# A change to a kernel

A Trainium2 kernel in raw Bass. Each change is traced through the code before it is run; then its result is given, and at the end why.

## The inputs

From the reference program:

~~~python
D_MODEL = 1024
BATCH = 1
SEQ = 512
DEPTH = 1
HEAD_DIM = 64
NSA_HEADS = 8
NSA_GROUPS = 2
NSA_REP = NSA_HEADS // NSA_GROUPS
CMP_BLOCK = 32
CMP_STRIDE = 16
CMP_HIDDEN = 256
SEL_BLOCK = 64
SEL_TOPK = 16
NSA_WINDOW = 512
NSA_QBLOCK = 128
SWA_HEADS = 8
SWA_KV_HEADS = 2
SWA_REP = SWA_HEADS // SWA_KV_HEADS
SWA_WINDOW = 128
SWA_QBLOCK = 128
D_FF = 4 * D_MODEL
NUM_BUCKETS = 32
MAX_DISTANCE = 1024
N_BIAS_HEADS = NSA_HEADS + SWA_HEADS
RMS_EPS = 1e-6
NSA_Q_DIM = NSA_HEADS * HEAD_DIM
NSA_KV_DIM = NSA_GROUPS * HEAD_DIM
SWA_Q_DIM = SWA_HEADS * HEAD_DIM
SWA_KV_DIM = SWA_KV_HEADS * HEAD_DIM
IN_SIZES = (NSA_Q_DIM,) + (NSA_KV_DIM,) * 6 + (3 * NSA_HEADS, SWA_Q_DIM, SWA_KV_DIM, SWA_KV_DIM, D_MODEL, D_MODEL)
IN_DIM = int(sum(IN_SIZES))
IN_OFFSETS = tuple(int(o) for o in np.cumsum(IN_SIZES)[:-1])
DEPTH_2 = 2
GRID_W = 64
CTX_LEN = 256
A_HEADS = D_MODEL // (2 * HEAD_DIM)
A_WIDTH = A_HEADS * 2 * HEAD_DIM
A_IN_WIDTH = 4 * A_WIDTH
B_KV_HEADS = 4
def setup_inputs(seed=0):
    out = dict(first_inputs(seed))
    for name, value in second_inputs(seed + 1).items():
        if name != "x":
            out[name + "_2"] = value
    return out
def setup_inputs(seed=0):
    import zlib
    import numpy as np
    out = dict(_drawn_inputs(seed))
    spreads = {}
    factors = {'attn_sinks': 8.0,
     'b_mod_2': 7.546,
     'norm_g_2': 7.92,
     'a_lambda_q1_2': 8.0,
     'a_lambda_k1_2': 200.0,
     'a_lambda_q2_2': 3.334,
     'a_lambda_k2_2': 2.982,
     'a_subln_g_2': 8.0,
     'b_sink_2': 8.0,
     'final_g_2': 20.784}
    for name, (base, spread) in spreads.items():
        noise = np.random.default_rng([zlib.crc32(name.encode()), seed]).standard_normal(out[name].shape)
        drawn = base * np.exp(spread * noise) if base else spread * noise
        out[name] = jnp.asarray(drawn.astype(out[name].dtype))
    for name, factor in factors.items():
        out[name] = (out[name] * factor).astype(out[name].dtype)
    return out
~~~

## The kernel

This version passes the check below. Parts that the changes do not touch are left out, as marked.

~~~python
from contextlib import ExitStack
import concourse.bass as bass
from concourse import mybir
F32 = mybir.dt.float32
F32R = mybir.dt.float32r
ALU = mybir.AluOpType
ACT = mybir.ActivationFunctionType
AX = mybir.AxisListType
P = 128
D = 1024
KT = D // P
S = 512
C = 256
SC = S + C
QT = S // P
HD = 64
REP = 4
NCMP = 31
HID = 256
EPS = 1e-6
SUB_EPS = 1e-5
LAM_INIT = 0.8 - 0.6
BIG = 1e30
GELU_C = 0.7978845608028654
RAW = 4
MRAW = 4
SPL = 2
BUCKETS = 32
TBL = 640
N_ATT = 25
N_G = 16
N_UP = 8
N_OUT = 8
N_MLP = 64
N_MOD = 48
N_A = 32
N_B = 20
U_ATT = 0
U_G = U_ATT + N_ATT
U_UP = U_G + N_G
U_OUT = U_UP + N_UP
U_MLP = U_OUT + N_OUT
U_A = U_MLP + N_MLP
U_AO = U_A + N_A
U_B = U_AO + N_OUT
U_BO = U_B + N_B
U_END = U_BO + N_OUT
G_MIX_PRE, G_MIX_POST, G_MLP_PRE, G_MLP_POST, G_A, G_B, G_FINAL = range(7)
SHUFFLE = [(i + 16) % 32 for i in range(32)]
def build(nc, t, out):
    base = 16512
    KB = 1024
    with ExitStack() as ctx:
        def at(name, kb, shape, dt=F32):
            return nc.alloc_sbuf_tensor_at(name, shape, dt, offset=base + int(kb * KB))
        def sem(name):
            return ctx.enter_context(nc.semaphore(name))
# ... lines 58 to 69 left out
        rstd = at("rstd", c0 + 4.5, [P, SC])
        sq = at("sq", c0 + 7.5, [P, 2, SC])
# ... lines 72 to 74 left out
        def sm(n):
            a = small[:, o_[0]:o_[0] + n]
            o_[0] += n
            return a
# ... lines 79 to 88 left out
        subs = sm(1)
# ... lines 90 to 98 left out
        zero = sm(1)
        tick = sm(3)
# ... lines 101 to 119 left out
        FW = 3 * 256 + 8
# ... lines 121 to 152 left out
        a_g = [at("a_g0", z + 54, [P, SC]), at("a_g1", z + 30, [P, SC])]
        a_vT = at("a_vT", z + 33, [P, SC])
        ropea = at("ropea", z + 36, [P, 3, S])
        a_sq = at("a_sq", z + 42, [P, SC])
        cos_t = at("cos_t", z + 57, [P, S])
        sin_t = at("sin_t", z + 59, [P, S])
        a_p = [[at(f"a_p{n}{m}", o, [P, SC]) for m, o in enumerate(os)]
               for n, os in enumerate(((z + 61, z + 64), (z + 67, z + 70), (z + 45, c0 + 9.5)))]
# ... lines 161 to 176 left out
        ps = ctx.enter_context(nc.psum_tensor("ps", [P, 8, 512], F32))
        def pair(n):
            return ps[:, 2 * n:2 * n + 2].rearrange("p b c -> p (b c)")
        dbias = nc.dram_tensor("dbias", [16, P, TBL], F32, kind="Internal").ap()
        gates = nc.dram_tensor("gates", [8, P, 2, S], F32, kind="Internal").ap()
# ... lines 182 to 196 left out
        PHASES = ["prep", "nsa", "up", "wout", "norm2", "mlp", "norm3", "heads", "ao", "norm4", "bqkv", "battn"]
        phase_end = sem("phase_end")
        def end_phase(eng, name):
            eng.drain().then_inc(phase_end, 1)
        def begin_after(eng, name):
            eng.wait_ge(phase_end, 3 * (PHASES.index(name) + 1))
        class Own:
            n = 0
        def done(ins):
            Own.n += 1
            ins.then_inc(v_self, 1)
        def settle(v):
            v.wait_ge(v_self, Own.n)
        def split_high(act, u, i=None, step=0):
            if u >= U_END and i is None:
                return
            v = lambda c: c if i is None else i * step + c
            assert step % RAW == 0
            act.wait_ge(raw_in[u % RAW], 16 * (u // RAW + 1) if i is None else i * (16 * step // RAW) + 16 * (u // RAW + 1))
            if u >= SPL:
                act.wait_ge(unit, v(u - SPL + 1))
            nc.scalar.activation(w_h[:, u % SPL], raw[:, u % RAW], ACT.Copy).then_inc(w_hi, 1)
        def load_unit(sp, u, src, i=None, step=0):
            if u >= RAW:
                sp.wait_ge(w_lo, u - RAW + 1 if i is None else i * step + (u - RAW + 1))
            sp.dma_start(raw[:, u % RAW], src).then_inc(raw_in[u % RAW], 16)
        def products(u, parts, k0=0, k1=KT, first=True, last=True):
            for k in range(k0, k1):
                for wi, w in ((0, w_h), (1, w_l)):
                    for o, xh, xl in parts:
                        mm = nc.tensor.matmul(o, w[:, u % SPL, k], xh(k), start=(first and k == k0 and wi == 0),
                                              stop=(last and k == k1 - 1 and wi == 1))
                    if wi == 0:
                        for o, xh, xl in parts:
                            mm = nc.tensor.matmul(o, w[:, u % SPL, k], xl(k), start=False, stop=False)
            return mm
        def split_ready(pe, u, i=None, step=0):
            pe.wait_ge(w_lo, u + 1 if i is None else i * step + (u + 1))
        def unit_done(eng, u, i=None, step=0):
            eng.wait_ge(unit, u + 1 if i is None else i * step + (u + 1))
        NORM_SEMS = ["src", "sq", "add", "mm", "ln", "r", "t", "hi", "lo"]
# ... lines 238 to 240 left out
            def __init__(self, **counts):
                self.base = dict(Norm.ends)
                for n in NORM_SEMS:
                    Norm.ends[n] += counts.get(n, 1 if n in ("mm", "ln", "r") else 8)
                self.src, self.sq, self.add, self.mm, self.ln, self.r, self.t, self.hi, self.lo = \
                    [Norm.sems[n] for n in NORM_SEMS]
            def wait(self, eng, name, count):
                eng.wait_ge(Norm.sems[name], self.base[name] + count)
        def square_tile(act, nm, k, src, n):
            if k >= 2:
                nm.wait(act, "add", k - 1)
            nc.scalar.activation(sq[:, k % 2, 0:n], src, ACT.Square).then_inc(nm.sq, 1)
        def add_square(v, nm, k, n):
            nm.wait(v, "sq", k + 1)
            if k == 0:
                nc.vector.tensor_copy(sqsum[:, 0:n], sq[:, 0, 0:n]).then_inc(nm.add, 1)
            else:
                nm.wait(v, "add", k)
                nc.vector.tensor_tensor(sqsum[:, 0:n], sqsum[:, 0:n], sq[:, k % 2, 0:n], ALU.add).then_inc(nm.add, 1)
        def sum_features(pe, nm, n, bank, added=KT):
            nm.wait(pe, "add", added)
            mm = nc.tensor.matmul(ps[:, bank, 0:min(n, S)], ones[:], sqsum[:, 0:min(n, S)], start=True, stop=True)
            if n > S:
                mm = nc.tensor.matmul(ps[:, bank + 1, 0:n - S], ones[:], sqsum[:, S:n], start=True, stop=True)
            mm.then_inc(nm.mm, 1)
        def make_rstd(act, nm, n, bank):
            nm.wait(act, "mm", 1)
            src = ps[:, bank:bank + 2].rearrange("p b c -> p (b c)")[:, 0:n]
            nc.scalar.activation(rstd[:, 0:n], src, ACT.Ln, bias=eps_t[:], scale=1.0 / D).then_inc(nm.ln, 1)
            nm.wait(act, "ln", 1)
            nc.scalar.activation(rstd[:, 0:n], rstd[:, 0:n], ACT.Exp, scale=-0.5).then_inc(nm.r, 1)
        none = dict(src=0, t=0, hi=0, lo=0)
        nm1 = Norm(src=0)
# ... lines 274 to 308 left out
        ha = {n: sem("ha_" + n) for n in
              ["q", "k", "v", "g", "gt", "rope", "ro", "vt", "ve", "s", "m", "e", "a", "t", "te", "pv", "sq", "st",
               "ln", "r", "o", "hi", "lo", "w", "c", "on"]}
        def wait_head(eng, name, head, per, k):
            i, c = head
            if i is not None:
                eng.wait_ge(ha[name], i * (2 * per) + (c * per + k))
            elif c * per + k > 0:
                eng.wait_ge(ha[name], c * per + k)
        def all_heads(eng, turn):
            turn((None, 0), True)
            with eng.Fori(0, 3) as i:
                turn((i, 1), True)
                turn((i, 2), True)
            turn((None, 7), False)
        hb = {n: sem("hb_" + n) for n in ["ev", "rope", "free", "gt", "vt", "ve"]}
        class Attn:
            def __init__(self, name, steps, slots, width, sbuf, ptbuf, sbn, finish):
                self.steps, self.slots, self.width, self.sb, self.pt, self.sbn, self.finish = \
                    steps, slots, width, sbuf, ptbuf, sbn, finish
                self.s, self.m, self.e, self.p, self.t, self.te, self.o, self.oh, self.ol, self.k = \
                    [sem(f"{name}_{n}") for n in ("s", "m", "e", "p", "t", "te", "o", "oh", "ol", "k")]
                self.tb = 2
                self.between_pe = self.between_act = self.between_dve = lambda eng, x: None
                self.blk = [sum(len(x["blocks"]) for x in steps[:n]) for n in range(len(steps) + 1)]
                self.grp = [sum(x["last"] for x in steps[:n]) for n in range(len(steps) + 1)]
            def sbank(self, m):
                if self.slots == 4:
                    return ps[:, m % 4]
                return pair(m % 2)
# ... lines 339 to 360 left out
            def turn(b):
                x = A.blk[n] + b
                if x >= A.tb:
                    pe.wait_ge(A.te, x - A.tb + 1)
                o, w = st["blocks"][b]
                for r in (0, 2, 1, 3):
                    y = r % 2 * 2 + r // 2
                    mm = nc.tensor.transpose(ps[0:w, 4 + x % A.tb, y * P:(y + 1) * P],
                                             A.sb[n % A.sbn][:, r, o:o + w], ident[:])
                mm.then_inc(A.t, 1)
# ... lines 371 to 392 left out
        def attn_pe(pe, A):
            attn_scores(pe, A, 0)
            attn_scores(pe, A, 1)
            for n in range(len(A.steps)):
                attn_scores(pe, A, n + 2, range(REP) if A.slots == 4 else (0, 1))
                attn_out(pe, A, n)
        def attn_act(act, A):
            def turned(n):
                st = A.steps[n]
                for b, (o, w) in enumerate(st["blocks"]):
                    x = A.blk[n] + b
                    act.wait_ge(A.t, x + 1)
                    if x >= 4:
                        need = x - 3
                        gd = sum(1 for s in range(len(A.steps)) if A.steps[s]["last"] and A.blk[s + 1] <= need)
                        if gd:
                            act.wait_ge(A.o, gd)
                        if need - gd:
                            act.wait_ge(A.k, need - gd)
                    nc.scalar.activation(A.pt[0:w, x % 4], ps[0:w, 4 + x % A.tb], ACT.Copy).then_inc(A.te, 1)
                    A.between_act(act, x)
            def finished(n):
                if A.steps[n]["last"]:
                    A.finish["act"](act, A, n, A.grp[n])
# ... lines 417 to 441 left out
        def fixn(A, n):
            return sum(1 for s in A.steps[:n] if s["sink"] is not None or s["clamp"])
        def attn_dve(v, A):
            def finished(n):
                if A.steps[n]["last"]:
                    A.finish["dve"](v, A, n, A.grp[n])
# ... lines 448 to 495 left out
        def two(x):
            return x.rearrange("p (r h) -> p r h", h=2)
        def by_head(x):
            return x.rearrange("p (h r) -> p r h", h=2)
        def o_view(x):
            return x.rearrange("p (r q) -> p r q", r=REP)
        def fin1_act(act, A, n, g):
            act.wait_ge(A.o, g + 1)
            h, l = A.steps[n]["dst"]
            nc.scalar.activation(h, o_view(ps[:, 6 + g % 2]), ACT.Copy).then_inc(A.oh, 1)
        def fin1_dve(v, A, n, g):
            h, l = A.steps[n]["dst"]
            v.wait_ge(A.oh, g + 1)
            nc.vector.tensor_tensor(l, o_view(ps[:, 6 + g % 2]), h.bitcast(F32), ALU.subtract).then_inc(A.ol, 1)
        def fin2_act(act, A, n, g):
            act.wait_ge(A.oh, g + 1)
            h, l, gg, tmp = A.steps[n]["dst"]
            nc.scalar.activation(h, tmp, ACT.Copy).then_inc(A.k2, 1)
        def fin2_dve(v, A, n, g):
            h, l, gg, tmp = A.steps[n]["dst"]
            v.wait_ge(A.o, g + 1)
            if g:
                v.wait_ge(A.k2, g)
                v.wait_ge(A.ol, g)
            nc.vector.scalar_tensor_tensor(out=tmp, in0=o_view(ps[:, 6 + g % 2]), scalar=0.5, in1=gg,
                                           op0=ALU.mult, op1=ALU.mult).then_inc(A.oh, 1)
            v.wait_ge(A.k2, g + 1)
            nc.vector.tensor_tensor(l, tmp, h.bitcast(F32), ALU.subtract).then_inc(A.ol, 1)
        def halves(h):
            return slice(h * HD, (h + 1) * HD)
# ... lines 526 to 588 left out
        def gate_tiles(pe, x):
            for y in (2 * x, 2 * x + 1):
                j, k = divmod(y, KT)
                u = U_G + j
                if k == 0:
                    split_ready(pe, u)
                    if j:
                        pe.wait_ge(g_tanh, j)
                mm = products(u, [(ps[:, 5], lambda k: x1h[:, k, :], lambda k: x1l[:, k, :])], k, k + 1,
                              first=(k == 0), last=(k == KT - 1))
                if k == KT - 1:
                    mm.then_inc(unit, 1)
        def gate_out(act, x):
            if x % 4 != 3:
                return
            j = x // 4
            unit_done(act, U_G + j)
            if j >= 3:
                act.wait_ge(g_out[j % 3], 16 * (j // 3))
            nc.scalar.activation(g_stage[:, j % 3, :], ps[:, 5], ACT.Tanh, scale=0.5).then_inc(g_tanh, 1)
            split_high(act, U_G + j + 2)
            act.wait_ge(g_tanh, j + 1)
            act.dma_start(gates[j // 2, :, j % 2, :], g_stage[:, j % 3, :]).then_inc(g_out[j % 3], 16)
# ... lines 612 to 616 left out
        def _(sp):
            for dst, name in ((ident[:], "ident"), (gains, "gains"), (bmod, "bmod"), (lamv[0:HD], "lamv"),
                              (subg, "subg"), (w2[:], "w2"), (pos[:], "pos"), (onehot[:], "onehot"),
                              (blhs[0:BUCKETS], "rel_bias"), (blhs[BUCKETS:34], "selrows"), (cmask[:], "cmask")):
                sp.dma_start(dst, t[name]).then_inc(const_in, 16)
            sp.dma_start(sinks, bass.AP(t["sinks"].tensor, 0, [[0, P], [1, 24]])).then_inc(const_in, 16)
            for u in range(RAW):
                load_unit(sp, u, t["w_att"][u])
            sp.wait_ge(brow_ok, 2)
            sp.dma_start(dbias, brow[:].unsqueeze(1).to_broadcast([16, P, TBL])).then_inc(dbias_in, 16)
            sp.wait_ge(dbias_in, 16)
            sp.dma_start(strip_n[:], bass.AP(dbias.tensor, 127, [[TBL - 1, P], [P * TBL, 8], [1, 512]])).then_inc(strips_in, 16)
            sp.dma_start(strip_s[:], bass.AP(dbias.tensor, 8 * P * TBL + 383, [[TBL - 1, P], [P * TBL, 8], [1, 256]])).then_inc(strips_in, 16)
            for u in range(RAW, N_ATT):
                load_unit(sp, u, t["w_att"][u])
# ... lines 632 to 670 left out
        def _(g):
            def low(u, i=None):
                g.wait_ge(w_hi, u + 1 if i is None else i * 4 + (u + 1))
                nc.gpsimd.tensor_tensor(w_l[:, u % SPL], raw[:, u % RAW], w_h[:, u % SPL].bitcast(F32),
                                        ALU.subtract).then_inc(w_lo, 1)
            head = U_END % 4
            for u in range(head):
                low(u)
            with g.Fori(0, (U_END - head) // 4) as i:
                for j in range(4):
                    low(head + j, i)
        CONSTS = 16 * 12
        @block.tensor
        def _(pe):
# ... lines 685 to 688 left out
            pe.wait_ge(boot, 3)
            nc.tensor.matmul(ps[:, 5, 0:2], ones[0:HD, :], lamp[0:HD, :], start=True, stop=True).then_inc(cvec, 1)
            sum_features(pe, nm1, S, 4)
            plain = [(lambda k: x1h[:, k, :], lambda k: x1l[:, k, :])]
# ... lines 693 to 712 left out
                    def fr(f, kv=kv, kk=kk):
                        return lambda k: bass.AP(f, kv * FW + kk * 8 + k, [[2 * FW, P], [256, 3], [8, 32]])
# ... lines 715 to 750 left out
            def out_products(n, u0, yh, yl, wide):
                with pe.Fori(0, 2) as i:
                    for j in range(4):
# ... lines 754 to 765 left out
                        else:
                            products(u0 + j, parts).then_inc(unit, 1)
            out_products(0, U_OUT, y1h, y1l, False)
            sum_features(pe, nm2a, S, 4, KT + 2)
# ... lines 770 to 799 left out
            def project(head, pos, n):
                i, c = head
                for x in range(pos, pos + n):
                    j, k = divmod(x, KT)
                    u = U_A + 4 * c + j
                    if k == 0:
                        split_ready(pe, u, i, 8)
                        wait_head(pe, "gqkv"[j], head, 1, 1 if j else 0)
                    if i is None and c == 0 and j == 0:
                        nm3b.wait(pe, "lo", k + 1)
                    mm = products(u, [(ps[:, 0], lambda k: x2h[:, k, 0:S], lambda k: x2l[:, k, 0:S]),
                                      (ps[:, 1, 0:C], lambda k: x2h[:, k, S:SC], lambda k: x2l[:, k, S:SC])],
                                  k, k + 1, first=(k == 0), last=(k == KT - 1))
                    if k == KT - 1:
                        mm.then_inc(unit, 1)
            def attend(head, more):
                i, c = head
                pos = [0]
                aq, ak = a_q[c % 2], a_k[c % 2]
                def dense(n):
                    if more:
                        project((i, c + 1), pos[0], n)
                        pos[0] += n
                def score(qt, m):
                    wait_head(pe, "m", head, 12, 2 * qt + m)
                    ms = slice(m * HD, (m + 1) * HD)
                    q = aq[ms, qt * P:(qt + 1) * P]
                    if qt < QT:
                        nc.tensor.matmul(ps[:, 2], q, ak[ms, 0:S], start=True, stop=True)
                        mm = nc.tensor.matmul(ps[:, 3, 0:C], q, ak[ms, S:SC], start=True, stop=True)
                    else:
                        mm = nc.tensor.matmul(ps[:, 2, 0:C], q, ak[ms, S:SC], start=True, stop=True)
                    mm.then_inc(ha["s"], 1)
                def turns(qt):
                    wait_head(pe, "a", head, 6, qt + 1)
                    if qt == 0:
                        wait_head(pe, "ve", head, 1, 1)
                    else:
                        wait_head(pe, "te", head, 6, qt)
                    for b in range(6 if qt < QT else 2):
                        mm = nc.tensor.transpose(ps[:, 4 + b // 4, (b % 4) * P:(b % 4 + 1) * P],
                                                 a_p[qt % 3][0][:, b * P:(b + 1) * P], ident[:])
                    mm.then_inc(ha["t"], 1)
                wait_head(pe, "ro", head, 2, 2)
                score(0, 0)
                dense(2)
                score(0, 1)
                dense(2)
                wait_head(pe, "v", head, 1, 1)
                wait_head(pe, "ln", head, 1, 0)
                for b in range(6):
                    mm = nc.tensor.transpose(ps[:, 4 + b // 4, (b % 4) * P:(b % 4 + 1) * P], a_vT[:, b * P:(b + 1) * P], ident[:])
                mm.then_inc(ha["vt"], 1)
                score(1, 0)
                dense(2)
                score(1, 1)
                dense(2)
                for qt, (n0, n1, n2) in enumerate(((1, 1, 1), (1, 1, 2), (1, 0, 2), (1, 1, 1))):
                    score(qt + 2, 0)
                    dense(n0)
                    score(qt + 2, 1)
                    dense(n1)
                    turns(qt)
                    dense(n2)
                turns(4)
                dense(1)
                wait_head(pe, "on", head, 1, 0)
                wait_head(pe, "te", head, 6, 4)
                for b in range(6):
                    mm = nc.tensor.matmul(ps[:, 6], a_v[:, b, :], a_pt[:, b, :], start=(b == 0), stop=(b == 5))
                dense(2)
                turns(5)
                dense(2)
                wait_head(pe, "te", head, 6, 6)
                for b in range(2):
                    mm = nc.tensor.matmul(ps[:, 7, 0:C], a_v[:, 4 + b, :], a_pt2[:, b, :], start=(b == 0), stop=(b == 1))
                mm.then_inc(ha["pv"], 1)
                dense(6)
                wait_head(pe, "sq", head, 1, 1)
                nc.tensor.matmul(ps[:, 4], ones[:], a_sq[:, 0:S], start=True, stop=True)
                nc.tensor.matmul(ps[:, 5, 0:C], ones[:], a_sq[:, S:SC], start=True, stop=True).then_inc(ha["st"], 1)
            project((None, 0), 0, 4 * KT)
            all_heads(pe, attend)
            end_phase(pe, "heads")
            begin_after(pe, "heads")
            out_products(1, U_AO, x2h, x2l, True)
            end_phase(pe, "ao")
            begin_after(pe, "ao")
            sum_features(pe, nm4, SC, 6)
            end_phase(pe, "norm4")
            for u in range(N_B):
                split_ready(pe, U_B + u)
                if u >= 2:
                    pe.wait_ge(hb["free"], u - 1)
                parts = [(ps[:, 2 * (u % 2)], lambda k: x2h[:, k, 0:S], lambda k: x2l[:, k, 0:S])]
                if 8 <= u < 12:
                    parts.append((ps[:, 2 * (u % 2) + 1, 0:C], lambda k: x2h[:, k, S:SC], lambda k: x2l[:, k, S:SC]))
                if u == 0:
                    for k in range(KT):
                        nm4.wait(pe, "lo", k + 1)
                        mm = products(U_B, parts, k, k + 1, first=(k == 0), last=(k == KT - 1))
                    mm.then_inc(unit, 1)
                else:
                    products(U_B + u, parts).then_inc(unit, 1)
                if u == 13:
                    for n in range(2):
                        if n:
                            pe.wait_ge(hb["ve"], 1)
                        for b in range(6):
                            mm = nc.tensor.transpose(ps[:, 4 + b // 4, (b % 4) * P:(b % 4 + 1) * P],
                                                     b_vT[:, n, b * P:(b + 1) * P], ident[:])
                        mm.then_inc(hb["vt"], 1)
# ... lines 912 to 919 left out
        def _(act):
            for h in range(2):
                hs = slice(h * KT // 2, (h + 1) * KT // 2)
                act.dma_start(xin[:, hs], t["xT"][:, hs]).then_inc(x_in[h], 16)
            for k in range(KT):
# ... lines 925 to 938 left out
            for u in range(N_ATT):
# ... lines 940 to 951 left out
                if u == 10:
                    act.wait_ge(gel_t, 1)
                    nc.scalar.activation(gl2[:], gl1[:], ACT.Tanh, scale=GELU_C).then_inc(th_a, 1)
                if u == 18:
                    nc.scalar.activation(vT[:, 3, :], ps[:, 0], ACT.Tanh, scale=0.5).then_inc(th_a, 1)
            end_phase(act, "prep")
            begin_after(act, "prep")
# ... lines 959 to 972 left out
            with act.Fori(0, 2) as i:
                for j in range(4):
# ... lines 975 to 978 left out
                    nm2a.wait(act, "add", i * 4 + (j + 1))
                    nc.scalar.activation(sq[:, j % 2, 0:S], ps[:, j % 2], ACT.Square).then_inc(wo_free[0], 1)
            make_rstd(act, nm2a, S, 4)
            end_phase(act, "wout")
# ... lines 983 to 985 left out
            act.wait_ge(crow_in, 16)
            nc.scalar.activation(ctanh[:], crow[:], ACT.Tanh, scale=0.5).then_inc(c_tanh, 1)
            for k in range(KT):
                nm2b.wait(act, "src", k + 1)
# ... lines 990 to 1021 left out
            def shifted(nm, l):
                for k in range(KT):
                    nm.wait(act, "t", k + 1)
                    for w, a, b in ((0, 0, S), (1, S, SC)):
                        ins = nc.scalar.activation(x2h[:, k, a:b], xn2[:, k % 2, a:b], ACT.Identity,
                                                   bias=mod[:, l * 24 + k, w:w + 1])
                    ins.then_inc(nm.hi, 1)
# ... lines 1029 to 1033 left out
            def take(head, j, ahead):
                i, c = head
                unit_done(act, U_A + 4 * c + j, i, 8)
                src = pair(0)[:, 0:SC]
                if j == 0:
                    nc.scalar.activation(a_q[c % 2][:], src, ACT.Copy, scale=-0.125).then_inc(ha["q"], 1)
                elif j == 1:
                    nc.scalar.activation(a_k[c % 2][:], src, ACT.Copy).then_inc(ha["k"], 1)
                elif j == 2:
                    nc.scalar.activation(a_vT[:], src, ACT.Copy).then_inc(ha["v"], 1)
                else:
                    nc.scalar.activation(a_g[c % 2][:], src, ACT.Tanh, scale=0.5).then_inc(ha["gt"], 1)
                if ahead:
                    split_high(act, U_A + 4 * c + j + 2, i, 8)
            def attend(head, more):
                i, c = head
                def exps(qt, m):
                    n = SC if qt < QT else C
                    cc = 2 * (qt % 3) + m
                    wait_head(act, "m", head, 12, 2 * qt + m + 1)
                    buf = a_p[qt % 3][m][:, 0:n]
                    nc.scalar.activation(buf, buf, ACT.Exp, bias=negm[:, cc:cc + 1], scale=-1.0,
                                         accum_out=sums[:, cc:cc + 1]).then_inc(ha["e"], 1)
                def turned(qt):
                    wait_head(act, "t", head, 6, qt + 1)
                    if qt < QT:
                        nc.scalar.activation(a_pt[:, :, qt * P:(qt + 1) * P],
                                             pair(2)[:, 0:SC].rearrange("p (b q) -> p b q", b=6), ACT.Copy).then_inc(ha["te"], 1)
                    else:
                        nc.scalar.activation(a_pt2[:, :, (qt - QT) * P:(qt - QT + 1) * P],
                                             pair(2)[:, 0:C].rearrange("p (b q) -> p b q", b=2), ACT.Copy).then_inc(ha["te"], 1)
                exps(0, 0)
                exps(0, 1)
                wait_head(act, "vt", head, 1, 1)
                nc.scalar.activation(a_v[:].rearrange("p b e -> p (b e)"), pair(2)[:, 0:SC], ACT.Copy).then_inc(ha["ve"], 1)
                exps(1, 0)
                exps(1, 1)
                if more:
                    take((i, c + 1), 0, True)
                for qt in range(6):
                    if qt < 4:
                        exps(qt + 2, 0)
                        if qt == 2 and more:
                            take((i, c + 1), 1, True)
                        exps(qt + 2, 1)
                    if qt == 5 and more:
                        take((i, c + 1), 2, True)
                    turned(qt)
                wait_head(act, "pv", head, 1, 1)
                wait_head(act, "on", head, 1, 0)
                nc.scalar.activation(a_sq[:], pair(3)[:, 0:SC], ACT.Square).then_inc(ha["sq"], 1)
                if more:
                    take((i, c + 1), 3, True)
                wait_head(act, "st", head, 1, 1)
                nc.scalar.activation(rstd[:], pair(2)[:, 0:SC], ACT.Ln, bias=seps_t[:], scale=1.0 / P).then_inc(ha["ln"], 1)
                wait_head(act, "ln", head, 1, 1)
                nc.scalar.activation(rstd[:], rstd[:], ACT.Exp, scale=-0.5).then_inc(ha["r"], 1)
            for j in range(4):
                take((None, 0), j, True)
            all_heads(act, attend)
            end_phase(act, "heads")
            begin_after(act, "heads")
            for k in range(KT):
                nc.scalar.activation(x2h[:, k, :], o2[:, k, :], ACT.Copy).then_inc(ha["hi"], 1)
            for j in range(N_OUT):
                unit_done(act, U_AO + j)
                split_high(act, U_AO + j + 2)
                act.wait_ge(wo_free[1], 2 + j + 1)
                square_tile(act, nm4, j, hc[:, j, :], SC)
            end_phase(act, "ao")
            begin_after(act, "ao")
# ... lines 1105 to 1110 left out
            for u in range(N_B):
# ... lines 1112 to 1114 left out
                if u < 8:
                    nc.scalar.activation(b_q[:, u, :], ps[:, 2 * b], ACT.Copy, scale=-0.125).then_inc(hb["free"], 1)
                elif u < 10:
                    nc.scalar.activation(b_k[:, u - 8, :], pair(b)[:, 0:SC], ACT.Copy).then_inc(hb["free"], 1)
                elif u < 12:
                    nc.scalar.activation(b_vT[:, u - 10, :], pair(b)[:, 0:SC], ACT.Copy).then_inc(hb["free"], 1)
                else:
                    nc.scalar.activation(b_g[:, u - 12, :], ps[:, 2 * b], ACT.Tanh, scale=0.5).then_inc(hb["gt"], 1)
                    if u == 14:
                        pass
# ... lines 1125 to 1137 left out
        def _(v):
# ... lines 1139 to 1150 left out
            lv = lamv[0:HD].rearrange("p (a b) -> p a b", b=2)
            nc.vector.tensor_tensor(lamp[0:HD], lv[:, :, 0], lv[:, :, 1], ALU.mult).then_inc(boot, 2)
            for k in range(KT // 2, KT):
                add_square(v, nm1, k, S)
# ... lines 1155 to 1160 left out
            def normed(nm, k, src, gain, dst_t, n):
                if k >= 2:
                    nm.wait(v, "lo", k - 1)
                nc.vector.scalar_tensor_tensor(out=dst_t(k), in0=src, scalar=gain, in1=rstd[:, 0:n],
                                               op0=ALU.mult, op1=ALU.mult).then_inc(nm.t, 1)
            def lowed(nm, k, dst_t, lo_dst, hi_src):
                nm.wait(v, "hi", k + 1)
                nc.vector.tensor_tensor(lo_dst(k), dst_t(k), hi_src(k).bitcast(F32), ALU.subtract).then_inc(nm.lo, 1)
            def norm_tiles(nm, src, gain, dst_t, lo_dst, hi_src, n):
                nm.wait(v, "r", 1)
                for k in range(KT):
                    normed(nm, k, src(k), gain(k), dst_t, n)
                    if k:
                        lowed(nm, k - 1, dst_t, lo_dst, hi_src)
                lowed(nm, KT - 1, dst_t, lo_dst, hi_src)
# ... lines 1176 to 1277 left out
            with v.Fori(0, 2) as i:
                for j in range(4):
                    v.wait_ge(wo_free[0], i * 4 + (j + 3))
                    nm2a.wait(v, "add", i * 4 + (j + 2))
                    nc.vector.tensor_tensor(sqsum[:, 0:S], sqsum[:, 0:S], sq[:, j % 2, 0:S], ALU.add).then_inc(nm2a.add, 1)
            nm2a.wait(v, "r", 1)
            end_phase(v, "wout")
            begin_after(v, "wout")
            v.wait_ge(x_in[0], 32)
            def post_norm(nmb, gain_row, n2):
                for k in range(KT):
                    done(nc.vector.scalar_tensor_tensor(out=f_t[:, k, :], in0=f_t[:, k, :], scalar=gains[:, gain_row, k:k + 1],
                                                        in1=rstd[:, 0:S], op0=ALU.mult, op1=ALU.mult))
                for k in range(KT):
                    settle(v)
                    nc.vector.tensor_tensor(hc[:, k, 0:S], hc[:, k, 0:S], f_t[:, k, :], ALU.add).then_inc(nmb.src, 1)
                    if k:
                        add_square(v, nmb, k - 1, n2)
                add_square(v, nmb, KT - 1, n2)
# ... lines 1297 to 1309 left out
            with v.Fori(0, 4) as i:
                for j in range(16):
# ... lines 1312 to 1323 left out
                    if j % 4 != 3:
# ... lines 1325 to 1327 left out
                        for w in range(2):
                            v.wait_ge(mod_mul, i * 24 + (2 * c + w + 2))
                            nc.vector.memset(tick[:, w:w + 1], 0.0)
                            nc.vector.tensor_tensor_reduce(
                                out=terms[:], in0=mraw[:, c % MRAW].rearrange("p k m -> p (k m)"), in1=crow[:, w, :],
                                scale=0.5, scalar=0.0, op0=ALU.mult, op1=ALU.add,
                                accum_out=mcol[:, c, w:w + 1]).then_inc(mod_mul, 1)
                v.wait_ge(mod_mul, i * 24 + 26)
                nc.vector.tensor_tensor(mod[:, bass.ds(i * 12, 12), :], mcol,
                                        bmod[:, bass.ds(i * 12, 12)].unsqueeze(2).to_broadcast([P, 12, 2]),
                                        ALU.add).then_inc(mod_ev, 1)
            for k in range(KT):
# ... lines 1340 to 1351 left out
            def modulated(nm, l):
                parts = lambda k: ((0, S, mulx[:, l, 0, k:k + 1], mod[:, l * 24 + k, 0:1]),
                                   (S, SC, mulx[:, l, 1, k:k + 1], mod[:, l * 24 + k, 1:2]))
                def low(k):
                    nm.wait(v, "hi", k + 1)
                    for a, b, mul, shift in parts(k):
                        ins = nc.vector.scalar_tensor_tensor(out=x2l[:, k, a:b], in0=xn2[:, k % 2, a:b], scalar=shift,
                                                             in1=x2h[:, k, a:b].bitcast(F32), op0=ALU.add, op1=ALU.subtract)
                    ins.then_inc(nm.lo, 1)
                nm.wait(v, "r", 1)
                for k in range(KT):
                    if k >= 2:
                        nm.wait(v, "lo", k - 1)
                    for a, b, mul, shift in parts(k):
                        ins = nc.vector.scalar_tensor_tensor(out=xn2[:, k % 2, a:b], in0=hc[:, k, a:b], scalar=mul,
                                                             in1=rstd[:, a:b], op0=ALU.mult, op1=ALU.mult)
                    ins.then_inc(nm.t, 1)
                    if k:
                        low(k - 1)
                low(KT - 1)
            modulated(nm3b, 0)
            end_phase(v, "norm3")
            begin_after(v, "norm3")
            v.wait_ge(tab_in, 32)
            def rotate(head, n, ready):
                x = (a_q, a_k)[n][head[1] % 2]
                wait_head(v, ready, head, 1, 1)
                wait_head(v, "ro", head, 2, n)
                nc.vector.tensor_tensor(ropea[:, 2, :], x[:, 0:S], cos_t[:], ALU.mult).then_inc(ha["c"], 1)
                nc.vector.stream_shuffle(ropea[:, 0, :], x[:, 0:S], SHUFFLE).then_inc(ha["c"], 1)
                wait_head(v, "c", head, 6, 3 * n + 2)
                nc.vector.tensor_tensor(ropea[:, 1, :], ropea[:, 0, :], sin_t[:], ALU.mult).then_inc(ha["c"], 1)
                wait_head(v, "c", head, 6, 3 * n + 3)
                nc.vector.tensor_tensor(x[:, 0:S], ropea[:, 1, :], ropea[:, 2, :], ALU.add).then_inc(ha["ro"], 1)
            def gate_up(head):
                g = a_g[head[1] % 2]
                wait_head(v, "gt", head, 1, 1)
                nc.vector.scalar_tensor_tensor(out=g[:], in0=g[:], scalar=1.0, in1=pair(0)[:, 0:SC], op0=ALU.add,
                                               op1=ALU.mult).then_inc(ha["g"], 1)
            def output(head):
                i, c = head
                wait_head(v, "r", head, 1, 1)
                nc.vector.scalar_tensor_tensor(out=a_sq[:], in0=pair(3)[:, 0:SC], scalar=subs, in1=rstd[:], op0=ALU.mult,
                                               op1=ALU.mult).then_inc(ha["on"], 1)
                wait_head(v, "on", head, 1, 1)
                dst = o2[:, c, :] if i is None else o2[:, bass.ds(i * 2 + c, 1), :].rearrange("p a s -> p (a s)")
                nc.vector.tensor_tensor(dst, a_sq[:], a_g[c % 2][:], ALU.mult).then_inc(ha["o"], 1)
            def attend(head, more):
                i, c = head
                def mins(qt):
                    n = SC if qt < QT else C
                    wait_head(v, "t", head, 6, qt - 2)
                    for m in range(2):
                        wait_head(v, "s", head, 12, 2 * qt + m + 1)
                        cc = 2 * (qt % 3) + m
                        nc.vector.memset(tick[:, 0:1], 0.0)
                        nc.vector.tensor_tensor_reduce(
                            out=a_p[qt % 3][m][:, 0:n], in0=pair(1)[:, 0:n], in1=zero.to_broadcast([P, n]), scale=1.0,
                            scalar=3e38, op0=ALU.add, op1=ALU.min, accum_out=negm[:, cc:cc + 1]).then_inc(ha["m"], 1)
                def combine(qt):
                    n = SC if qt < QT else C
                    cc = 2 * (qt % 3)
                    wait_head(v, "e", head, 12, 2 * qt + 2)
                    nc.vector.reciprocal(rs[:, cc:cc + 2], sums[:, cc:cc + 2]).then_inc(ha["w"], 1)
                    wait_head(v, "w", head, 18, 3 * qt + 1)
                    nc.vector.tensor_tensor(wgt[:, cc:cc + 1], rs[:, cc + 1:cc + 2], lam, ALU.mult).then_inc(ha["w"], 1)
                    wait_head(v, "w", head, 18, 3 * qt + 2)
                    p0, p1 = [x[:, 0:n] for x in a_p[qt % 3]]
                    nc.vector.tensor_scalar(p1, p1, wgt[:, cc:cc + 1], None, ALU.mult).then_inc(ha["w"], 1)
                    wait_head(v, "w", head, 18, 3 * qt + 3)
                    nc.vector.scalar_tensor_tensor(out=p0, in0=p0, scalar=rs[:, cc:cc + 1],
                                                   in1=p1, op0=ALU.mult, op1=ALU.subtract).then_inc(ha["a"], 1)
                mins(0)
                mins(1)
                for qt in range(6):
                    combine(qt)
                    if qt == 0 and c > 0:
                        output((i, c - 1))
                    if qt < 4:
                        mins(qt + 2)
                if more:
                    rotate((i, c + 1), 0, "q")
                    rotate((i, c + 1), 1, "k")
                    gate_up((i, c + 1))
            rotate((None, 0), 0, "q")
            rotate((None, 0), 1, "k")
            gate_up((None, 0))
            all_heads(v, attend)
            output((None, 7))
            end_phase(v, "heads")
            begin_after(v, "heads")
            def residual(n, l, u0, wide, nm):
                v.drain().then_inc(wo_free[n], 2)
                for j in range(KT):
                    unit_done(v, u0 + j)
                    gcol = mod[:, l * 24 + 16 + j, :]
                    for w, a, b in ((0, 0, S), (1, S, SC))[0:1 + wide]:
                        src = (pair(j % 2) if wide else ps[:, j % 2])[:, a:b]
                        ins = nc.vector.scalar_tensor_tensor(out=hc[:, j, a:b], in0=src, scalar=gcol[:, w:w + 1],
                                                             in1=hc[:, j, a:b], op0=ALU.mult, op1=ALU.add)
                    ins.then_inc(wo_free[n], 1)
                    if j:
                        add_square(v, nm, j - 1, SC if wide else S)
                add_square(v, nm, KT - 1, SC if wide else S)
# ... lines 1456 to 1464 left out
            for u in range(N_B):
# ... lines 1466 to 1479 left out
                if u == 13:
                    for n in range(2):
                        v.wait_ge(hb["vt"], n + 1)
                        nc.vector.tensor_copy(b_v[:, :, n * P:(n + 1) * P],
                                              pair(2)[:, 0:SC].rearrange("p (b d) -> p b d", b=6)).then_inc(hb["ve"], 1)
            v.wait_ge(tab_in, 64)
            end_phase(v, "bqkv")
# ... lines 1487 to 1492 left out
            for k in range(KT):
                nc.vector.scalar_tensor_tensor(out=xo[:, k, :], in0=hc[:, k, 0:S], scalar=gains[:, G_FINAL, k:k + 1],
                                               in1=rstd[:, 0:S], op0=ALU.mult, op1=ALU.mult).then_inc(nm5.t, 1)
def _units(w):
    import numpy as np
    k, m = w.shape
    return np.ascontiguousarray(w.reshape(k // 1024, 8, 128, m // 128, 128).transpose(3, 0, 2, 1, 4))
# ... lines 1500 to 1530 left out
def kernel(x, norm_mix_pre, norm_mix_post, norm_mlp_pre, norm_mlp_post, w_in, cmp_pos_k, cmp_w1_k, cmp_w2_k, cmp_pos_v,
# ... lines 1532 to 1538 left out
    def cols(a):
        a = np.asarray(a)
        return np.moveaxis(a.reshape(a.shape[:-1] + (-1, P)), -1, 0)
    def tmajor(a):
        a = np.asarray(a)
        return a.reshape(a.shape[0], KT, P).transpose(2, 1, 0)
    def pair_heads(n_kv, rep, w):
        i = np.arange(n_kv * rep * HD).reshape(n_kv // 2, 2, rep, HD)
        return w + i.transpose(0, 2, 1, 3).reshape(-1)
# ... lines 1548 to 1587 left out
    for name, a in ins.items():
        a = np.ascontiguousarray(a)
        arrays["in_" + name] = a
        t[name] = nc.dram_tensor("in_" + name, a.shape, mb.dt.from_np(a.dtype), kind="ExternalInput").ap()
    out = nc.dram_tensor("out", (P, KT, S), mb.dt.float32, kind="ExternalOutput").ap()
# ... lines 1593 to 1597 left out
~~~

## The check

Each version is built for the chip and then run in the instruction-level simulator with its race detector on. The run must end, and the outputs must be finite and agree with the reference within bounds. A version can fail by a data race, a semaphore race, a deadlock, NaN or inf, wrong values, a read of memory that it has not written, or a refusal by the build. The simulator fills memory that was never written with NaN and refuses most reads of bytes that still belong to an earlier tile.

## Change 1, to the kernel above

~~~diff
--- before.py
+++ after.py
@@ -820,16 +820,18 @@
                     if more:
                         project((i, c + 1), pos[0], n)
                         pos[0] += n
-                def score(qt, m):
-                    wait_head(pe, "m", head, 12, 2 * qt + m)
-                    ms = slice(m * HD, (m + 1) * HD)
-                    q = aq[ms, qt * P:(qt + 1) * P]
-                    if qt < QT:
-                        nc.tensor.matmul(ps[:, 2], q, ak[ms, 0:S], start=True, stop=True)
-                        mm = nc.tensor.matmul(ps[:, 3, 0:C], q, ak[ms, S:SC], start=True, stop=True)
-                    else:
-                        mm = nc.tensor.matmul(ps[:, 2, 0:C], q, ak[ms, S:SC], start=True, stop=True)
-                    mm.then_inc(ha["s"], 1)
+                def scores(qt):
+                    wait_head(pe, "m", head, 12, 2 * qt)
+                    if qt == 0:
+                        wait_head(pe, "on", head, 1, 0)
+                    parts = [(0, C, S)] if qt >= QT else [(0, S, 0), (S, C, S)]
+                    for o, n, key in parts:
+                        for m in range(2):
+                            ms = slice(m * HD, (m + 1) * HD)
+                            mm = nc.tensor.matmul(pair(1 + 2 * m)[:, o:o + n], aq[ms, qt * P:(qt + 1) * P], ak[ms, key:key + n],
+                                                  start=True, stop=True)
+                            if key == S:
+                                mm.then_inc(ha["s"], 1)
                 def turns(qt):
                     wait_head(pe, "a", head, 6, qt + 1)
                     if qt == 0:
@@ -841,29 +843,23 @@
                                                  a_p[qt % 3][0][:, b * P:(b + 1) * P], ident[:])
                     mm.then_inc(ha["t"], 1)
                 wait_head(pe, "ro", head, 2, 2)
-                score(0, 0)
-                dense(2)
-                score(0, 1)
+                scores(0)
                 dense(2)
                 wait_head(pe, "v", head, 1, 1)
                 wait_head(pe, "ln", head, 1, 0)
                 for b in range(6):
                     mm = nc.tensor.transpose(ps[:, 4 + b // 4, (b % 4) * P:(b % 4 + 1) * P], a_vT[:, b * P:(b + 1) * P], ident[:])
                 mm.then_inc(ha["vt"], 1)
-                score(1, 0)
+                scores(1)
+                dense(4)
+                for qt in range(4):
+                    scores(qt + 2)
+                    dense(2)
+                    turns(qt)
+                    dense(1 + qt % 2)
+                turns(4)
                 dense(2)
-                score(1, 1)
-                dense(2)
-                for qt, (n0, n1, n2) in enumerate(((1, 1, 1), (1, 1, 2), (1, 0, 2), (1, 1, 1))):
-                    score(qt + 2, 0)
-                    dense(n0)
-                    score(qt + 2, 1)
-                    dense(n1)
-                    turns(qt)
-                    dense(n2)
-                turns(4)
-                dense(1)
-                wait_head(pe, "on", head, 1, 0)
+                wait_head(pe, "m", head, 12, 12)
                 wait_head(pe, "te", head, 6, 4)
                 for b in range(6):
                     mm = nc.tensor.matmul(ps[:, 6], a_v[:, b, :], a_pt[:, b, :], start=(b == 0), stop=(b == 5))
@@ -1080,7 +1076,7 @@
                         take((i, c + 1), 2, True)
                     turned(qt)
                 wait_head(act, "pv", head, 1, 1)
-                wait_head(act, "on", head, 1, 0)
+                wait_head(act, "o", head, 1, 0)
                 nc.scalar.activation(a_sq[:], pair(3)[:, 0:SC], ACT.Square).then_inc(ha["sq"], 1)
                 if more:
                     take((i, c + 1), 3, True)
@@ -1388,14 +1384,18 @@
                 wait_head(v, "gt", head, 1, 1)
                 nc.vector.scalar_tensor_tensor(out=g[:], in0=g[:], scalar=1.0, in1=pair(0)[:, 0:SC], op0=ALU.add,
                                                op1=ALU.mult).then_inc(ha["g"], 1)
+            def gated(head):
+                g = a_g[head[1] % 2]
+                wait_head(v, "sq", head, 1, 1)
+                wait_head(v, "g", head, 1, 1)
+                nc.vector.tensor_tensor(g[:], g[:], pair(3)[:, 0:SC], ALU.mult).then_inc(ha["on"], 1)
             def output(head):
                 i, c = head
                 wait_head(v, "r", head, 1, 1)
-                nc.vector.scalar_tensor_tensor(out=a_sq[:], in0=pair(3)[:, 0:SC], scalar=subs, in1=rstd[:], op0=ALU.mult,
-                                               op1=ALU.mult).then_inc(ha["on"], 1)
                 wait_head(v, "on", head, 1, 1)
                 dst = o2[:, c, :] if i is None else o2[:, bass.ds(i * 2 + c, 1), :].rearrange("p a s -> p (a s)")
-                nc.vector.tensor_tensor(dst, a_sq[:], a_g[c % 2][:], ALU.mult).then_inc(ha["o"], 1)
+                nc.vector.scalar_tensor_tensor(out=dst, in0=a_g[c % 2][:], scalar=subs, in1=rstd[:], op0=ALU.mult,
+                                               op1=ALU.mult).then_inc(ha["o"], 1)
             def attend(head, more):
                 i, c = head
                 def mins(qt):
@@ -1404,9 +1404,9 @@
                     for m in range(2):
                         wait_head(v, "s", head, 12, 2 * qt + m + 1)
                         cc = 2 * (qt % 3) + m
-                        nc.vector.memset(tick[:, 0:1], 0.0)
+                        nc.vector.memset(tick[:, m:m + 1], 0.0)
                         nc.vector.tensor_tensor_reduce(
-                            out=a_p[qt % 3][m][:, 0:n], in0=pair(1)[:, 0:n], in1=zero.to_broadcast([P, n]), scale=1.0,
+                            out=a_p[qt % 3][m][:, 0:n], in0=pair(1 + 2 * m)[:, 0:n], in1=zero.to_broadcast([P, n]), scale=1.0,
                             scalar=3e38, op0=ALU.add, op1=ALU.min, accum_out=negm[:, cc:cc + 1]).then_inc(ha["m"], 1)
                 def combine(qt):
                     n = SC if qt < QT else C
@@ -1429,9 +1429,10 @@
                         output((i, c - 1))
                     if qt < 4:
                         mins(qt + 2)
+                    if qt in (3, 4) and more:
+                        rotate((i, c + 1), qt - 3, "qk"[qt - 3])
+                gated(head)
                 if more:
-                    rotate((i, c + 1), 0, "q")
-                    rotate((i, c + 1), 1, "k")
                     gate_up((i, c + 1))
             rotate((None, 0), 0, "q")
             rotate((None, 0), 1, "k")
~~~

### Trace

1. The diff, in order.
- PE: `score(qt, m)` becomes `scores(qt)`. Map m=0 goes to `pair(1)` (banks 2, 3) and map m=1 to `pair(3)` (banks 6, 7). It waits on `m`, and for qt=0 also on `on`.
- PE: the score/dense/turns schedule is rewritten. Before the output product in bank 6, `on` is replaced by `m` at 12.
- ACT: the wait before `Square` into `a_sq` changes from `on` to `o`.
- DVE: new `gated` multiplies `a_g` by `pair(3)` and increments `on`. `output` now reads `a_g` and `rstd`, writes `o2` and increments `o`.
- DVE: `mins` reads `pair(1 + 2 * m)` and clears `tick[:, m:m + 1]`.
- DVE: `rotate` of the next head moves to after qt=3 and qt=4. `gated(head)` follows the loop.

2. Matmul shapes and increments. For qt=0..3, `parts` is (0,512,0) and (512,256,512). The issue order is bank 2 (m0), bank 6 (m1), bank 3 (m0, inc), bank 7 (m1, inc). For qt=4,5 it is bank 2 columns 0:256 (inc), then bank 6 (inc). That gives two `s` increments per qt and 12 per head, matching `wait_head(v, "s", head, 12, 2 * qt + m + 1)`. The first increment must cover banks 2 and 3. The Trainium skill's TensorE page states that matmuls complete in program order, so it does. No output exceeds a bank.

3. Do the two row tiles collide? m=0 uses partitions 0-63 and m=1 uses 64-127, so they may overlap in the array. The PSUM page warns of two row tiles writing one bank × quadrant. Here m0 owns banks 2, 3 and m1 owns 6, 7, so they share none. While DVE reads pair(1) after the first increment, PE may still write bank 7, which is a different bank.

4. Reuse of the score banks. `scores(qt)` waits for `m` at 12h+2qt, which means both `mins` of qt-1 have completed. At qt=0 it is 12h, the previous head's last. The output product writes bank 6 after `wait_head(pe, "m", head, 12, 12)`, so every `mins` of the head has finished with banks 6, 7. The bank 7 product follows on the same queue.

5. Could the next head's `scores(0)` overwrite an output still being read? Readers of pair(3) are `Square` and `gated`. `gated` waits `sq` at h+1, then increments `on`. PE for head h waits `on` at h: nothing for head 0, 1 for head 1, 7 for head 7. Both reads are complete. `output` no longer reads PSUM, so its later position does no harm.

6. `a_g` and `gated`. `gate_up(h)` increments `g`, and `gated` waits `g` at h+1 before its in-place multiply. `output` waits `on` at h+1. The same-engine read-after-write pairs are therefore closed by semaphores, as the VectorE page requires. The next writer of a given `a_g` buffer is `take` j=3 for head h+1, into the buffer last read by `output(h-1)`. ACT has passed `wait_head(act, "o", head, 1, 0)`, o≥h, just before. Parity is c%2 in and out of the loop, since the head index is 2i+c. Closed.

7. `rstd` and `a_sq`. `Ln` of head h overwrites `rstd`, read by `output(h-1)`; the same `o` wait orders it. `a_sq` is now read only by the PE statistics matmuls, and ACT waited for `st` of the previous head. With DVE no longer writing `a_sq`, dropping `on` there loses nothing.

8. Arithmetic. Formerly (o·subs·rstd)·g, now (g·o)·subs·rstd. The statistics still come from raw o. Only rounding changes. One PSUM input in `gated` and none in `output` are legal.

9. Dense count. The old sum is 8+13+11=32. The new one is 2+4, then 3+4+3+4=14, then 2, 2, 2, 6, again 32=4·KT. Every unit of the next head finishes.

10. Does the new placement deadlock? x=0..7 (unit j=0) ends after `scores(2)`, which needs m=4 within the head; `mins(1)` needs only `s` and old `t`. ACT's `take` 0 then runs. x=8 needs `q` and comes after `turns(0)`, which needs `combine(0)` and `ve`; ACT gives `ve` before `take` 0. No cycle.

11. Middle trip, qt=2. x=13, 14 precede `turns(2)` and x=15 follows it. ACT sits at `exps(4,0)`, then `take` 1 waiting for x=15. `turns(2)` needs a=3 (e=6, already given) and te=2 (`turned(1)`, earlier on ACT). So PE reaches x=15. At qt=3, `scores(5)` needs m=10: `mins(4)` needs t=2 and s=10, both supplied. x=16 needs `k` from `take` 1. `turns(3)` needs te=3, and `turned(2)` has its t=3.

12. DVE's moved rotates. `rotate q` after `mins(5)` needs `take` 0, long past. `rotate k` after `combine(4)` needs `take` 1, which depends on x=15 and m for `exps(4,0)`, all earlier. `combine(5)` follows with e=12. Then x=23 ends unit j=2 before `turns(5)`; `turns(5)` needs te=5, given before `take` 2; x=24 needs `v`. Closed.

13. Tail. PE x=26..31 complete j=3. ACT needs `pv` and o=h, the latter supplied at DVE qt=0 from the previous head's `r`. `Square` gives `sq`; `gated` runs, `take` 3 gives `gt`, `gate_up` gives `g`. The next head's `scores(0)` sees `on`, and its x=0 sees `g`. Head 7 has no dense work; `gated(7)` precedes `output((None, 7))`.

14. Rotate buffers. The next head's `a_q`/`a_k` halves have other parity than those PE reads now. `ropea` spans z+36..z+42, clear of the printed `a_p`, `a_vT`, `a_g` and `a_sq`. The waits on `c` (per 6) and `ro` (per 2) keep their order, since one engine increments each. Lines 161 to 176, holding some addresses, are left out; no guess is made about them.

15. Banks 4, 5 and `a_p`. The V transposes still wait `ln`, and turns wait `ve`/`te`. `mins(0)` still waits t at 6h-2, after the old a_p[0] was transposed. `tick` was allocated three columns, so column 1 exists. `mins` still keeps one memset before each reduce.

16. Weighing. No fault was found. The riskiest new access is the score write into banks 6, 7, shared with the head output; it is closed by `wait_head(pe, "on", head, 1, 0)` on entry and `wait_head(pe, "m", head, 12, 12)` before the product. The remaining doubt is in the left-out addresses. The forecast is a pass.

Verdict before the run: it passes the check (chance of passing: 90 in 100).

### Result

The version passed the check. It also gave the right result on a Trainium2 chip.

## Why change 1 passed

A near version failed with a data race:

~~~text
PsumBankConflict: PSUM bank conflict (core 0): DVE READ(ps) and the earlier Activation READ(ps) both use PSUM bank 6, partitions 0-31, and nothing orders them: the earlier instruction is Activation instruction #653 and engine DVE is only synchronized with Activation instructions through #652.
Prior Instruction I-8079 : ACT Activation wait:S[ha_pv]>=1 out=[dt.float32@a_sq_120_set:[[768, 128], [1, 768]]] in=[dt.float32@ps_set+3072:[[4096, 128], [1, 768]], 0, 1, 0] func=ActivationFunctionType.Square  update:S[ha_sq]++1
[cut]
~~~

From that version to this one:

~~~diff
--- before.py
+++ after.py
@@ -1387,5 +1387,5 @@
             def gated(head):
                 g = a_g[head[1] % 2]
-                wait_head(v, "pv", head, 1, 1)
+                wait_head(v, "sq", head, 1, 1)
                 wait_head(v, "g", head, 1, 1)
                 nc.vector.tensor_tensor(g[:], g[:], pair(3)[:, 0:SC], ALU.mult).then_inc(ha["on"], 1)
~~~

The easiest place to break is the end of a head, where banks 6 and 7 have two readers on different engines. ACT runs `Square` on `pair(3)[:, 0:SC]`, and the new `gated` reads the same `pair(3)` on DVE. Both become possible once `pv` is reached.

The rule comes from the PSUM page of the Trainium skill: two engines on one bank and quadrant at once collide, reads against reads included. The message applies the same rule. In the near version `gated` waited on `pv`, which orders it only after PE's output product. The checker then named DVE READ(ps) against ACT instruction #653, the `Square` waiting on `S[ha_pv]>=1`, in bank 6, with DVE synchronized only through #652.

Here `wait_head(v, "sq", head, 1, 1)` waits for the increment attached to that very `Square`. It follows `pv` too, because `Square` itself waited on `pv`, so the product is also complete.

The next head's scores write banks 6 and 7 only after `wait_head(pe, "on", head, 1, 0)`. `on` is incremented by `gated`, which already followed `sq`, so both readers are done. Within a head, `wait_head(pe, "m", head, 12, 12)` holds the output product until the last `mins` has read its scores.

This version also gave the right result on a chip. The near version on a chip is not run.

The trace in hindsight. The forecast was right. Step 5 decided it: it has `gated` wait for `sq` and the next head's scores wait for `on`, so both readers of `pair(3)` finish before the overwrite. It used `sq` only for that, and never raised the collision of the two reads with each other, which is what the near version's message shows. Step 16 likewise names only the score write as the riskiest access.

Recounted: 8+13+11 = 32 dense tiles before and 2+4+14+2+2+2+6 = 32 after, 12 `s` increments per head, x=15 after `turns(2)` and x=23 before `turns(5)`. 

Step 14 left open the addresses in the left-out lines; the pass settles that doubt for this version. No step rested on a guess.

To carry over. When a change adds a DVE read of PSUM banks that ACT also reads, check that something orders the two reads, such as a wait on the ACT read's own completion semaphore, and not merely a wait on the PE write that fed both, since two unordered reads of one bank and quadrant by different engines also collide.
